# A change to a kernel

A Trainium2 kernel in Tile for eight cores. Each change is traced through the code before it is run; then its result is given, and at the end why.

## The reference

~~~python
import math
import jax, jax.numpy as jnp
from jax import lax
import numpy as np
D_MODEL = 1024
BATCH = 1
SEQ = 512
DEPTH = 1
D_MIX = D_MODEL
D_SSM = D_MIX // 2
D_FNO = D_MIX - D_SSM
SSM_GROUP = 16
N_SSM_GROUPS = D_SSM // SSM_GROUP
SSM_STATE = 64
N_FOURIER_GROUPS = 4
FOURIER_GROUP = D_FNO // N_FOURIER_GROUPS
DT_MIN = 1e-3
DT_MAX = 1e-1
PEER_HEADS = 8
PEER_NKEYS = 128
PEER_EXPERTS = PEER_NKEYS * PEER_NKEYS
PEER_TOPK = 16
PEER_QDIM = 256
PEER_HALF = PEER_QDIM // 2
PEER_BLOCK = 128
RMS_EPS = 1e-6
kernel_name = "hybrid_s5_fnet_peer_encoder_block"
def rmsnorm(x, g):
    xf = x.astype(jnp.float32)
    y = xf * lax.rsqrt(jnp.mean(xf * xf, axis=-1, keepdims=True) + RMS_EPS)
    return (y * g.astype(jnp.float32)).astype(x.dtype)
def _ssm_combine(e_i, e_j):
    a_i, b_i = e_i
    a_j, b_j = e_j
    return a_j * a_i, a_j * b_i + b_j
def s5_scan(u, a_re, a_im, log_step, b_re, b_im, c_re, c_im, reverse):
    f32 = jnp.float32
    lam = lax.complex(a_re.astype(f32), a_im.astype(f32))
    step = jnp.exp(log_step.astype(f32))[:, None]
    lam_bar = jnp.exp(lam * step)
    b = lax.complex(b_re.astype(f32), b_im.astype(f32))
    b_bar = ((lam_bar - 1.0) / lam)[..., None] * b
    c = lax.complex(c_re.astype(f32), c_im.astype(f32))
    bu = jnp.einsum("gpc,bsgc->bsgp", b_bar, u.astype(jnp.complex64))
    a = jnp.broadcast_to(lam_bar, (1, u.shape[1]) + lam_bar.shape)
    _, states = lax.associative_scan(_ssm_combine, (a, bu), axis=1, reverse=reverse)
    return jnp.einsum("gcp,bsgp->bsgc", c, states).real
def token_mixer(h, w_in, ssm_a_re, ssm_a_im, ssm_log_step, ssm_b_re, ssm_b_im,
                ssm_c_re, ssm_c_im, ssm_d, w_glu, w_fourier, w_out):
    bsz, seq, _ = h.shape
    f32 = jnp.float32
    z = h @ w_in
    u = z[..., :D_SSM].astype(f32).reshape(bsz, seq, N_SSM_GROUPS, SSM_GROUP)
    y = (s5_scan(u, ssm_a_re[0], ssm_a_im[0], ssm_log_step[0], ssm_b_re[0], ssm_b_im[0],
                 ssm_c_re[0], ssm_c_im[0], reverse=False)
         + s5_scan(u, ssm_a_re[1], ssm_a_im[1], ssm_log_step[1], ssm_b_re[1], ssm_b_im[1],
                   ssm_c_re[1], ssm_c_im[1], reverse=True)
         + ssm_d.astype(f32) * u)
    y = jax.nn.gelu(y.reshape(bsz, seq, D_SSM), approximate=False)
    y_ssm = (y * jax.nn.sigmoid(y @ w_glu.astype(f32))).astype(h.dtype)
    f = z[..., D_SSM:].astype(f32).reshape(bsz, seq, N_FOURIER_GROUPS, FOURIER_GROUP)
    f = jnp.fft.fft2(f, axes=(1, 3), norm="ortho").real.astype(h.dtype)
    y_fno = jnp.einsum("bsgc,gcd->bsgd", f, w_fourier).reshape(bsz, seq, D_FNO)
    return jnp.concatenate([y_ssm, y_fno], axis=-1) @ w_out
def peer_ffn(h, w_query, sub_keys, expert_u, expert_v):
    bsz, seq, d = h.shape
    tokens = h.reshape(-1, PEER_BLOCK, d)
    def block(xb):
        t = xb.shape[0]
        q = (xb @ w_query).reshape(t, PEER_HEADS, 2, PEER_HALF)
        scores = jnp.einsum("thpd,hpkd->thpk", q, sub_keys).astype(jnp.float32)
        s_val, s_idx = lax.top_k(scores, PEER_TOPK)
        cand = s_val[:, :, 0, :, None] + s_val[:, :, 1, None, :]
        cand_idx = s_idx[:, :, 0, :, None] * PEER_NKEYS + s_idx[:, :, 1, None, :]
        n_cand = PEER_TOPK * PEER_TOPK
        top_val, top_pos = lax.top_k(cand.reshape(t, PEER_HEADS, n_cand), PEER_TOPK)
        expert_idx = jnp.take_along_axis(cand_idx.reshape(t, PEER_HEADS, n_cand), top_pos, axis=-1)
        gate = jax.nn.softmax(top_val, axis=-1)
        u_sel = expert_u[expert_idx]
        v_sel = expert_v[expert_idx]
        pre = jnp.einsum("thkd,td->thk", u_sel, xb).astype(jnp.float32)
        act = (jax.nn.gelu(pre, approximate=False) * gate).astype(xb.dtype)
        return jnp.einsum("thk,thkd->td", act, v_sel)
    return lax.map(block, tokens).reshape(bsz, seq, d)
def setup_float32(seed: int = 0) -> dict:
    key = jax.random.key(0)
    ks = jax.random.split(key, 20)
    nrm = jax.random.normal
    G, P, Cg = N_SSM_GROUPS, SSM_STATE, SSM_GROUP
    n_idx = jnp.arange(P, dtype=jnp.float32)
    x = nrm(ks[0], (BATCH, SEQ, D_MODEL), jnp.float32)
    norm1_g = 1.0 + 0.02 * nrm(ks[1], (DEPTH, D_MODEL), jnp.float32)
    w_in = nrm(ks[2], (DEPTH, D_MODEL, D_MIX), jnp.float32) * D_MODEL ** -0.5
    ssm_a_re = -0.5 + 0.01 * nrm(ks[3], (DEPTH, 2, G, P), jnp.float32)
    ssm_a_im = math.pi * n_idx + 0.01 * nrm(ks[4], (DEPTH, 2, G, P), jnp.float32)
    ssm_log_step = jax.random.uniform(ks[5], (DEPTH, 2, G), jnp.float32,
                                      math.log(DT_MIN), math.log(DT_MAX))
    b_scale = (2.0 * Cg) ** -0.5
    ssm_b_re = nrm(ks[6], (DEPTH, 2, G, P, Cg), jnp.float32) * b_scale
    ssm_b_im = nrm(ks[7], (DEPTH, 2, G, P, Cg), jnp.float32) * b_scale
    c_scale = P ** -0.5
    ssm_c_re = nrm(ks[8], (DEPTH, 2, G, Cg, P), jnp.float32) * c_scale
    ssm_c_im = nrm(ks[9], (DEPTH, 2, G, Cg, P), jnp.float32) * c_scale
    ssm_d = nrm(ks[10], (DEPTH, G, Cg), jnp.float32)
    w_glu = nrm(ks[11], (DEPTH, D_SSM, D_SSM), jnp.float32) * D_SSM ** -0.5
    w_fourier = nrm(ks[12], (DEPTH, N_FOURIER_GROUPS, FOURIER_GROUP, FOURIER_GROUP),
                    jnp.float32) * FOURIER_GROUP ** -0.5
    w_out = nrm(ks[13], (DEPTH, D_MIX, D_MODEL), jnp.float32) * D_MIX ** -0.5
    norm2_g = 1.0 + 0.02 * nrm(ks[14], (DEPTH, D_MODEL), jnp.float32)
    w_query = nrm(ks[15], (DEPTH, D_MODEL, PEER_HEADS * PEER_QDIM), jnp.float32) * D_MODEL ** -0.5
    sub_keys = nrm(ks[16], (DEPTH, PEER_HEADS, 2, PEER_NKEYS, PEER_HALF), jnp.float32) * PEER_HALF ** -0.5
    expert_u = nrm(ks[17], (DEPTH, PEER_EXPERTS, D_MODEL), jnp.float32) * D_MODEL ** -0.5
    expert_v = nrm(ks[18], (DEPTH, PEER_EXPERTS, D_MODEL), jnp.float32) * PEER_HEADS ** -0.5
    final_g = 1.0 + 0.02 * nrm(ks[19], (D_MODEL,), jnp.float32)
    return {"x": x, "norm1_g": norm1_g, "w_in": w_in, "ssm_a_re": ssm_a_re,
            "ssm_a_im": ssm_a_im, "ssm_log_step": ssm_log_step, "ssm_b_re": ssm_b_re,
            "ssm_b_im": ssm_b_im, "ssm_c_re": ssm_c_re, "ssm_c_im": ssm_c_im,
            "ssm_d": ssm_d, "w_glu": w_glu, "w_fourier": w_fourier, "w_out": w_out,
            "norm2_g": norm2_g, "w_query": w_query, "sub_keys": sub_keys,
            "expert_u": expert_u, "expert_v": expert_v, "final_g": final_g}
def reference_float32(x, norm1_g, w_in, ssm_a_re, ssm_a_im, ssm_log_step, ssm_b_re, ssm_b_im,
              ssm_c_re, ssm_c_im, ssm_d, w_glu, w_fourier, w_out, norm2_g, w_query,
              sub_keys, expert_u, expert_v, final_g):
    for layer in range(DEPTH):
        h = rmsnorm(x, norm1_g[layer])
        x = x + token_mixer(h, w_in[layer], ssm_a_re[layer], ssm_a_im[layer],
                            ssm_log_step[layer], ssm_b_re[layer], ssm_b_im[layer],
                            ssm_c_re[layer], ssm_c_im[layer], ssm_d[layer], w_glu[layer],
                            w_fourier[layer], w_out[layer])
        h = rmsnorm(x, norm2_g[layer])
        x = x + peer_ffn(h, w_query[layer], sub_keys[layer], expert_u[layer], expert_v[layer])
    return rmsnorm(x, final_g)
_drawn_inputs = setup_float32
def setup_float32(seed=0):
    import zlib
    import numpy as np
    out = dict(_drawn_inputs(seed))
    spreads = {}
    factors = {'norm1_g': 2.806,
     'ssm_a_re': 64.0,
     'final_g': 8.041,
     'ssm_b_re': 2.685,
     'ssm_b_im': 2.727,
     'ssm_c_re': 2.715,
     'ssm_c_im': 2.677,
     'norm2_g': 4.136}
    for name, (base, spread) in spreads.items():
        noise = np.random.default_rng([zlib.crc32(name.encode()), seed]).standard_normal(out[name].shape)
        drawn = base * np.exp(spread * noise) if base else spread * noise
        out[name] = __import__('jax').numpy.asarray(drawn.astype(out[name].dtype))
    for name, factor in factors.items():
        out[name] = (out[name] * factor).astype(out[name].dtype)
    return out
def setup_inputs():
    return {k: jnp.asarray(v).astype(jnp.bfloat16) for k, v in setup_float32(0).items()}
def reference(**inputs):
    out = reference_float32(**{k: v.astype(jnp.float32) for k, v in inputs.items()})
    return jax.tree.map(lambda v: v.astype(jnp.bfloat16), out)
~~~

## The kernel

This version passes the check below. Parts that the changes do not touch are left out, as marked.

~~~python
import math
import ml_dtypes
import numpy as np
import concourse.bass as bass
from concourse import mybir
A = mybir.AluOpType
AF = mybir.ActivationFunctionType
BF = mybir.dt.bfloat16
F32 = mybir.dt.float32
U32 = mybir.dt.uint32
ET = mybir.EngineType
U16 = mybir.dt.uint16
PSUM = bass.MemoryType.PSUM
G8 = [list(range(8))]
ALL8 = ("core_a", "core_b", "hbm")
MAGIC = 12582912.0
NEG = -3.0e38
SEGS = [(0, 1, 16), (1, 1, 8), (2, 2, 5), (4, 4, 3), (8, 8, 1)]
NCAND = sum(n * m for _, n, m in SEGS)
def input_shard_spec():
    return {
        "ssm_a_re": (None, None, ALL8, None),
# ... lines 23 to 34 left out
    }
def _consts():
    bf = ml_dtypes.bfloat16
    n = np.arange(128)
    cc = np.cos(2 * np.pi * np.outer(n, n) / 128) / 16
    sc = np.sin(2 * np.pi * np.outer(n, n) / 128) / 16
    ew = np.zeros((128, 240))
    ew[np.arange(16), 112 + np.arange(16)] = 1.0
    e4 = (n[None, :] % 4 == n[:, None]).astype(np.float32)
    cbf = np.concatenate([np.eye(128), cc, sc, ew, e4], axis=1).astype(bf)
    tab = np.zeros((128, 4, 2, 257))
    s = np.arange(257)
    for lo in range(2):
        for tau in range(4):
            t = np.arange(64) * 8 + 2 * tau + lo
            ang = 2 * np.pi * (np.outer(t, s) % 512) / 512
            tab[lo * 64:(lo + 1) * 64, tau, 0] = np.cos(ang) / 16
            tab[lo * 64:(lo + 1) * 64, tau, 1] = -np.sin(ang) / 16
    tab = tab.astype(bf)
    kidx = np.zeros((4, 82))
    torder = np.array([0, 2, 4, 6, 1, 3, 5, 7])
    for d in range(2):
        for q in range(2):
            k = np.arange(9) if d == 0 else 8 - np.arange(9)
            w = 7 - torder if d == 0 else torder
            kidx[d * 2 + q] = np.concatenate([k, w, [1], 8 * np.arange(64)])
    kidx = np.broadcast_to(kidx.reshape(1, -1), (128, 328))
    pm = (n[:, None] % 64 == n[None, :] % 64) / 1024.0
    bo = (n[:, None] // 4 == n[None, :] // 4) / 1024.0
    cf = np.concatenate([pm, bo[:, :64]], axis=1).astype(np.float32)
    return cbf, tab, cf, kidx.astype(bf)
def kernel(tc, ins, outs):
    nc = tc.nc
    V, P, S, T = nc.vector, nc.gpsimd, nc.scalar, nc.tensor
    cbf_np, tab_np, cf_np, ck_np = _consts()
    cbf_d = nc.inline_tensor(cbf_np, name="c_bf")
    tab_d = nc.inline_tensor(tab_np, name="c_tab")
    cf_d = nc.inline_tensor(cf_np, name="c_f")
    ck_d = nc.inline_tensor(ck_np, name="c_k")
    x = ins["x"][0]
    out = outs[0][0]
    SIZE = {BF: 2, F32: 4, U32: 4}
    def bc(ap, dim, shape):
        return ap.unsqueeze(dim).to_broadcast(shape)
    def pe_t(o, i, idn):
        T.transpose(o, i, idn)
    with (
# ... lines 82 to 84 left out
        tc.tile_pool(name="ps", bufs=2, space=PSUM) as pp,
        tc.tile_pool(name="dr", bufs=1, space=bass.MemoryType.DRAM) as dp,
        tc.manual_schedule(engines={ET.PE, ET.Activation, ET.DVE, ET.Pool}),
    ):
        def ps_tp():
            return pp.tile([128, 1024], BF, name="tp", tag="tp")
        def ps_mm():
            return pp.tile([128, 512], F32, name="mm", tag="mm")
        def ps_acc(dt=F32):
            return pp.tile([128, 512 if dt == F32 else 1024], dt, name="acc", tag="acc", bufs=4)
        def warm(n):
            w_ = ps_acc()
            for _ in range(n):
                T.matmul(w_[:, 0:512], lhsT=ident, rhs=cbf[:, 0:512], start=True, stop=True)
        class Region:
            def __init__(self, off, size):
                self.off, self.end = off, off + size
                self.cur = off
            def tile(self, name, shape, dt=F32):
                n = SIZE[dt]
                for d in shape[1:]:
                    n *= d
                n = (n + 31) // 32 * 32
                assert self.cur + n <= self.end, (name, self.cur + n - self.end)
                t_ = sp.tile(shape, dt, name=name, offset=self.cur)
                self.cur += n
                return t_
            def sub(self, size):
                r = Region(self.cur, size)
                self.cur += size
                assert self.cur <= self.end
                return r
            def again(self):
                return Region(self.off, self.end - self.off)
        class Exchange:
            def __init__(self, outs_, n=1):
                self.cm = tc.collective(replica_groups=G8, shared_outs=[o[:] for o in outs_], sems=n)
                self.cc, self.outs, self.n = self.cm.__enter__(), outs_, []
            def send(self, dst, src, **kw):
                self.n.append(self.cc.remote_dma_broadcast_einops(
                    dst, src, remote_sem=self.cc.sems[len(self.n)], **kw))
            def close(self):
                for sem, n, o in zip(self.cc.sems, self.n, self.outs):
                    self.cc.wait_inc(sem, n, acquire=[o[:]])
                self.cm.__exit__(None, None, None)
        mem = Region(0, 207 * 1024 + 864)
        K = 1024
        cbf = mem.tile("cbf", [128, 752], BF)
        cf = mem.tile("cf", [128, 192])
        ck = mem.tile("ck", [128, 328], BF)
        ident = cbf[:, 0:128]
        ut_off = mem.cur
        UT = mem.tile("UT", [128, 8, 2048], BF)
        h2T = mem.tile("h2T", [128, 8, 64], BF)
        x2 = mem.tile("x2", [128, 512])
        gfin = mem.tile("gfin", [64, 256], BF)
        mhalf = mem.tile("mhalf", [128, 4])
        kiota = mem.tile("kiota", [128, 128], U32)
        rH, rV, rU, rQ, rS, rW, rG, rT, rX = (
            mem.sub(8 * K), mem.sub(32 * K), mem.sub(32 * K), mem.sub(36 * K), mem.sub(5 * K),
            mem.sub(16 * K), mem.sub(8 * K), mem.sub(8 * K), mem.sub(8 * K))
        rM = mem
        x2d = dp.tile([64, 1024], F32, name="x2d")
        bm = rH.tile("bm", [128, 4, 2, 2, 128], BF)
        cm = rH.tile("cm", [128, 4, 2, 2, 128], BF)
        xT = rV.tile("xT", [128, 4, 8, 128], BF)
        win_s = rV.tile("win_s", [128, 8, 64], BF)
        win_f = rV.tile("win_f", [128, 8, 128], BF)
        winT = rV.tile("winT", [128, 1024], BF)
        W = rV.tile("W", [128, 8, 192], BF)
        rWt = rV.sub(4 * 2304)
        wtmp = [rWt.tile(f"w{i}", [128, 4, 9, 16]) for i in range(4)]
        wc = rV.tile("wc", [128, 4, 2, 8, 16], BF)
        rVa = rV.sub(4 * K + 640)
        rVc = rQ.again()
        U = [rU.tile(f"U{i}", [128, 4, 1024], BF) for i in range(4)]
        wq = rS.tile("wq", [128, 8, 256], BF)
        sk = rS.tile("sk", [128, 2, 128], BF)
        skT = rS.tile("skT", [128, 2, 128], BF)
        wout = rW.tile("wout", [128, 8, 1024], BF)
        wglu = rG.tile("wglu", [64, 8, 512], BF)
        tab = rT.tile("tab", [128, 4, 2, 257], BF)
        mixT = rT.tile("mixT", [128, 8, 64], BF)
        x_sb = rX.tile("x_sb", [128, 4, 1024], BF)
        xown = rM.tile("xown", [128, 512], BF)
        rMr = rM.sub(3 * K + 512)
        rMt = rM.sub(2 * K)
        lsr = rM.tile("lsr", [128, 4], BF)
        are = rM.tile("are", [128, 4], BF)
        aim = rM.tile("aim", [128, 4], BF)
        br = rM.tile("br", [128, 2, 4, 16], BF)
        cl = rM.tile("cl", [128, 2, 2, 64], BF)
        dv = rM.tile("dv", [128, 4], BF)
        grow = rM.tile("grow", [16, 128], BF)
        g12 = rM.tile("g12", [128, 16], BF)
        g1, g2 = g12[:, 0:8], g12[:, 8:16]
        gf4 = rM.tile("gf4", [4, 256], BF)
        wf_raw = rM.tile("wf_raw", [128, 64], BF)
        ztab = rM.tile("ztab", [128, 2])
        for g in range(2):
            src = ins["ssm_log_step"][0].rearrange("d (q g) -> g d q", g=2)[g]
            (nc.scalar, nc.sync)[g].dma_start(
                out=lsr[g * 64:(g + 1) * 64, :].rearrange("p (d q) -> p d q", d=2),
                in_=bc(src, 0, [64, 2, 2]),
            )
        for eng, t_, nm in ((nc.sync, aim, "ssm_a_im"), (nc.gpsimd, are, "ssm_a_re")):
            eng.dma_start(
                out=t_[:].rearrange("p (d q) -> p d q", d=2),
# ... lines 193 to 198 left out
        for ri, nm in ((0, "ssm_b_re"), (1, "ssm_b_im")):
# ... lines 200 to 202 left out
            )
        ex1 = Exchange([mixT])
        xv = x.rearrange("(c tau lo) d -> lo c tau d", tau=4, lo=2)
        def load_x(th_):
            for lo in range(2):
                nc.sync.dma_start(out=x_sb[lo * 64:(lo + 1) * 64, 2 * th_:2 * th_ + 2, :],
                                  in_=xv[lo][:, 2 * th_:2 * th_ + 2, :])
        nc.sync.dma_start(out=cbf[:], in_=cbf_d[:])
        load_x(0)
        for i, nm in enumerate(("norm1_g", "norm2_g")):
            nc.sync.dma_start(out=grow[8 * i:8 * i + 8, :], in_=ins[nm][0].rearrange("(a p) -> a p", p=128))
        pid = nc.sync.partition_id()
        w_in = ins["w_in"][0].rearrange("(a p) c -> p a c", p=128)
        gpair = nc.s_assert_within((pid >> 1) * 128 + 512, 512, 896,
                                   skip_runtime_bounds_check_because="pid < 8")
        nc.sync.dma_start(out=win_f[:], in_=w_in[:, :, bass.ds(gpair, 128)])
        nc.sync.dma_start(out=wf_raw[:], in_=ins["w_fourier"][0, 0])
        nc.sync.dma_start(out=win_s[:], in_=w_in[:, :, bass.ds(pid * 64, 64)])
# ... lines 221 to 228 left out
        def after(dma, inst):
            tc.add_manual_dep(dma.ins, inst.ins.name,
                              mybir.DependencyInfo(mybir.DependencyClass.Sync, mybir.DependencyReason.DATA),
                              reason="keeps the DMA queues free for an exchange")
        def load_u(b, inst=None, i0=0, i1=4):
            for i in range(i0, i1):
                d_ = nc.sync.dma_start(out=U[b][:, i, :], in_=ue[b, i])
                if inst is not None:
                    after(d_, inst)
# ... lines 238 to 251 left out
        def ut(n):
            e, x = n // 2 * 2, n % 2
            tpu_ = ps_acc(BF)
            for a in range(4):
                for i in range(2):
                    pe_t(tpu_[:, (a * 2 + i) * 128:(a * 2 + i + 1) * 128],
                         U[e // 4][:, e % 4 + i, (x * 4 + a) * 128:(x * 4 + a + 1) * 128], ident)
            return lambda evac: evac(out=UT[:, 4 * x:4 * x + 4, e * 128:(e + 2) * 128], in_=tpu_[:].rearrange("p (a k) -> p a k", a=4))
        P.memset(mhalf[:], -0.5)
        epst = rM.tile("epst", [128, 1])
        P.memset(epst[:], 1e-6)
        st = rM.tile("st", [128, 4, 2, 64], BF)
# ... lines 264 to 266 left out
        step = rM.tile("step", [128, 4])
        ar = rM.tile("ar", [128, 4])
        at = rM.tile("at", [128, 4])
        den = rM.tile("den", [128, 2, 4])
        tm = rM.tile("tm", [128, 4])
        ari = rM.tile("ari", [128, 2, 4])
        kix = ck[:].rearrange("p (a k) -> p a k", a=4)
        mag = rM.tile("mag", [128, 4, 20])
        S.activation(step[:], lsr[:], AF.Exp)
        V.tensor_tensor(out=ar[:], in0=are[:], in1=step[:], op=A.mult)
        V.tensor_tensor(out=mag[:], in0=bc(ar[:], 2, [128, 4, 20]), in1=kix[:, :, 0:20], op=A.mult)
        V.scalar_tensor_tensor(out=at[:], in0=aim[:], scalar=1.0 / (2 * math.pi), in1=step[:],
                               op0=A.mult, op1=A.mult)
        S.activation(mag[:], mag[:], AF.Exp)
        S.activation(ztab[:, 1:2], ztab[:, 0:1], AF.Sin)
        def trig(reg, lo_, n):
            an = reg.tile(f"an{n}", [128, 2, 4, n])
            rnd = reg.tile(f"rnd{n}", [128, 2, 4, n])
            return (
                lambda e: e.tensor_tensor(out=an[:, 0], in0=bc(at[:], 2, [128, 4, n]),
                                          in1=kix[:, :, lo_:lo_ + n], op=A.mult),
                lambda e: e.tensor_scalar(out=an[:, 1], in0=an[:, 0], scalar1=0.25, scalar2=None, op0=A.add),
                lambda e: e.tensor_scalar(out=rnd[:], in0=an[:], scalar1=MAGIC, scalar2=MAGIC, op0=A.add,
                                          op1=A.subtract),
                lambda e: e.tensor_tensor(out=an[:], in0=an[:], in1=rnd[:], op=A.subtract),
                lambda dst: S.activation(dst[:], an[:], AF.Sin, scale=6.2831845),
            )
        trs = rM.tile("trs", [128, 2, 4, 18])
        trr = rMr.tile("trr", [128, 2, 4, 64])
# ... lines 296 to 300 left out
        V.tensor_tensor(out=den[:, 0], in0=are[:], in1=are[:], op=A.mult)
        V.tensor_tensor(out=tm[:], in0=aim[:], in1=aim[:], op=A.mult)
        ts_[1](V)
        V.tensor_tensor(out=den[:, 0], in0=den[:, 0], in1=tm[:], op=A.add)
# ... lines 305 to 308 left out
        V.tensor_tensor(out=ari[:, 0], in0=are[:], in1=den[:, 0], op=A.mult)
        V.tensor_tensor(out=ari[:, 1], in0=aim[:], in1=den[:, 0], op=A.mult)
        ss = rM.tile("ss", [128, 4])
        rst = rM.tile("rst", [128, 4])
        junk = rMt.again().tile("junk", [128, 1024], BF)
        def xt(tau, tpx):
            for a in range(8):
                pe_t(tpx[:, a * 128:(a + 1) * 128], x_sb[:, tau, a * 128:(a + 1) * 128], ident)
            return lambda e: e(out=xT[:, tau].rearrange("p a t -> p (a t)"), in_=tpx[:])
        def sq(tau):
            S.activation(junk[:], x_sb[:, tau, :], AF.Square, accum_out=ss[:, tau:tau + 1])
# ... lines 320 to 325 left out
        cw = rM.tile("cw", [128, 128], BF)
# ... lines 327 to 333 left out
        S.copy(out=cw[:], in_=cw_ps[:, 0:128])
        S.copy(out=winT[:, 0:512], in_=tpw[0][:, 0:512])
        xev0(S.copy)
        xev1(S.copy)
        pw = rM.tile("pw", [128, 2, 4, 18])
        npw = rM.tile("npw", [128, 2, 4, 9])
        V.tensor_tensor(out=pw[:, 1], in0=mag[:, :, 0:18], in1=trs[:, 0], op=A.mult)
        V.tensor_tensor(out=pw[:, 0], in0=mag[:, :, 0:18], in1=trs[:, 1], op=A.mult)
        t1 = rM.tile("t1", [128, 4, 4])
        cc_ = rM.tile("cc_", [128, 3, 4])
        V.tensor_tensor(out=t1[:, 1], in0=pw[:, 1, :, 17], in1=ari[:, 1], op=A.mult)
        V.tensor_tensor(out=t1[:, 3], in0=pw[:, 1, :, 17], in1=ari[:, 0], op=A.mult)
        V.scalar_tensor_tensor(out=t1[:, 0], in0=pw[:, 0, :, 17], scalar=-1.0, in1=ari[:, 0], op0=A.add, op1=A.mult)
        V.scalar_tensor_tensor(out=t1[:, 2], in0=pw[:, 0, :, 17], scalar=-1.0, in1=ari[:, 1], op0=A.add, op1=A.mult)
        V.tensor_tensor(out=cc_[:, 0], in0=t1[:, 0], in1=t1[:, 1], op=A.add)
        V.tensor_tensor(out=cc_[:, 2], in0=t1[:, 3], in1=t1[:, 2], op=A.subtract)
        V.tensor_tensor(out=cc_[:, 1], in0=t1[:, 2], in1=t1[:, 3], op=A.subtract)
        bb = rM.tile("bb", [128, 2, 4, 16])
        tb = rM.tile("tb", [128, 2, 4, 16])
        V.tensor_tensor(out=bb[:], in0=br[:], in1=cc_[:, 0].unsqueeze(1).unsqueeze(3).to_broadcast([128, 2, 4, 16]),
                        op=A.mult)
        V.tensor_tensor(out=tb[:], in0=br[:, ::-1], in1=bc(cc_[:, 1:3], 3, [128, 2, 4, 16]), op=A.mult)
        V.tensor_scalar(out=npw[:], in0=pw[:, :, :, 0:9], scalar1=-1.0, scalar2=None, op0=A.mult)
        V.tensor_tensor(out=bb[:], in0=bb[:], in1=tb[:], op=A.add)
        def outer(eng, o, scal, mat, n):
            eng.tensor_tensor(
                out=o, in0=bc(scal, 3, [128, 4, n, 16]), in1=bc(mat, 2, [128, 4, n, 16]), op=A.mult
            )
# ... lines 362 to 366 left out
        V.tensor_copy(out=g12[:], in_=tpg[:, 0:16])
        P.tensor_tensor(out=W[:, :, 0:64], in0=win_s[:], in1=bc(g1, 2, [128, 8, 64]), op=A.mult)
        V.tensor_copy(out=winT[:, 512:1024], in_=tpw[1][:, 0:512])
# ... lines 370 to 374 left out
        V.tensor_tensor(out=wc[:, :, 0], in0=w1, in1=w2, op=A.subtract)
        tr_[2](V)
        V.tensor_copy(out=cl[:, :, 1, :], in_=cl[:, :, 0, :])
# ... lines 378 to 385 left out
        xev2(V.tensor_copy)
        rVb = rVa.again()
        csel = rVb.tile("csel", [128, 2, 4, 16])
        for g in range(2):
# ... lines 390 to 393 left out
            )
        V.tensor_tensor(out=wc[:, :, 1], in0=w3, in1=w4, op=A.add)
        xev3(V.tensor_copy)
        sq(2)
        sq(3)
        V.tensor_scalar(out=rst[:], in0=ss[:], scalar1=1.0 / 1024, scalar2=1e-6, op0=A.mult, op1=A.add)
        clm = rVb.tile("clm", [128, 4, 2, 9, 16], BF)
        rV2 = Region(rQ.off + 8 * K, 9 * K)
        v1, v2, v3, v4 = [rV2.tile(f"v{i}", [128, 4, 9, 16]) for i in range(4)]
        outer(P, v3[:], npw[:, 1], csel[:, 0], 9)
        P.tensor_tensor(out=rst[:], in0=rst[:], in1=mhalf[:], op=A.pow)
        outer(P, v4[:], npw[:, 0], csel[:, 1], 9)
        P.tensor_tensor(out=clm[:, :, 1], in0=v3[:], in1=v4[:], op=A.add)
        tr_[3](V)
        zs = rM.tile("zs", [128, 2, 2, 4, 16], BF)
        zc = rM.tile("zc", [128, 4, 128], BF)
        zps = [ps_mm(), ps_mm()]
        def z(tau):
            zp = zps[tau // 2][:, (tau % 2) * 192:(tau % 2) * 192 + 192]
            for a in range(8):
                T.matmul(zp, lhsT=xT[:, tau, a, :], rhs=W[:, a, :], start=a == 0, stop=a == 7)
        def zev(tau):
            zp = zps[tau // 2][:, (tau % 2) * 192:(tau % 2) * 192 + 192]
            V.tensor_scalar(out=zs[:, :, :, tau, :], in0=zp[:, 0:64].rearrange("p (q g c) -> p q g c", q=2, g=2),
                            scalar1=rst[:, tau:tau + 1], scalar2=None, op0=A.mult)
        def zcev(tau):
            zp = zps[tau // 2][:, (tau % 2) * 192:(tau % 2) * 192 + 192]
            S.activation(zc[:, tau, :], zp[:, 64:192], AF.Copy, scale=rst[:, tau:tau + 1])
        def bmt(g):
            tpp = ps_tp()
            sl = slice(g * 64, (g + 1) * 64)
            for i in range(16):
                dq, ri, lo = i // 4, (i // 2) % 2, i % 2
                pe_t(tpp[sl, i * 64:(i + 1) * 64],
                     wc[sl, dq, ri, lo * 4:lo * 4 + 4, :].rearrange("p t c -> p (t c)"), ident[sl, sl])
            src = tpp[sl, :].rearrange("p (a k) -> p a k", k=64)
            dst = bm[sl, :, :, :, sl].rearrange("p a r l k -> p (a r l) k")
            S.copy(out=dst, in_=src)
        z(0)
        z(1)
# ... lines 434 to 446 left out
        S.activation(ztab[:, 1:2], ztab[:, 0:1], AF.Gelu)
        ut(0)(S.copy)
        cosr = trr[:, 1]
        sinr = trr[:, 0]
        rXa = rX.again()
        p1, p2, ws, rbc = [rXa.tile(nm, [128, 4, 2, 64]) for nm in ("p1", "p2", "ws", "rbc")]
        tpu = ps_tp()
# ... lines 454 to 456 left out
        uT = rM.tile("uT", [128, 2, 2, 64], BF)
        V.tensor_copy(out=uT[:].rearrange("p q l c -> p (q l c)"), in_=tpu[:, 0:256])
        P.tensor_tensor(out=clm[:, :, 0], in0=v1[:], in1=v2[:], op=A.subtract)
        P.tensor_copy(out=rbc[:].rearrange("p a r n -> p a (r n)"), in_=bc(mag[:, :, 19], 2, [128, 4, 128]))
        P.memset(rbc[:, :, :, 0:1], 0.0)
        bbh = rM.tile("bbh", [128, 2, 4, 16], BF)
        V.tensor_copy(out=bbh[:], in_=bb[:])
        dgd = rM.tile("dgd", [128, 2, 16], BF)
        for g in range(2):
            d64, d16 = slice(g * 64, g * 64 + 64), slice(g * 64, g * 64 + 16)
            V.tensor_tensor(out=dgd[d64], in0=bc(ident[d64, d16], 1, [64, 2, 16]),
                            in1=bc(dv[d64].rearrange("p (q g) -> p g q", g=2)[:, g], 2, [64, 2, 16]), op=A.mult)
        zn = rM.tile("zn", [128, 4, 64], BF)
        V.tensor_scalar(out=zn[:], in0=zc[:, :, 64:128], scalar1=-1.0, scalar2=None, op0=A.mult)
        xps = ps_mm()
        for d in range(2):
            for q in range(2):
                for ri in range(2):
                    dq = 2 * d + q
                    o = xps[:, (dq * 2 + ri) * 64:(dq * 2 + ri) * 64 + 64]
                    for lo in range(2):
                        r = uT[:, q, lo, :] if d == 0 else uT[:, q, lo, ::-1]
                        T.matmul(o, lhsT=bm[:, dq, ri, lo, :], rhs=r, start=lo == 0, stop=lo == 1)
        fps = ps_mm()
        def four(tau):
            for cs in range(2):
                T.matmul(fps[64:128, 0:257], lhsT=zc[:, tau, cs * 64:(cs + 1) * 64], rhs=tab[:, tau, cs, :],
                         start=tau == 0 and cs == 0, stop=False)
                T.matmul(fps[64:128, 257:512], lhsT=zn[:, tau, :] if cs else zc[:, tau, 0:64],
                         rhs=tab[:, tau, cs, 255:0:-1], start=False, stop=tau == 3 and cs == 1)
        four(0)
        kps = [ps_acc(), ps_acc()]
        for g in range(4):
            q, g2_ = g % 2, g // 2
# ... lines 491 to 493 left out
            def lh(d, ri):
                return bbh[sl, ri, 2 * d + q, :]
            def rh(d, ri, k0, k1):
                return clm[sl, 2 * d + q, ri, k0:k1, :].rearrange("p k c -> p (k c)")
            o = kps[g2_][0:16, q * 256:q * 256 + 240]
            for ri in range(2):
# ... lines 500 to 502 left out
            d16 = slice(g2_ * 64, g2_ * 64 + 16)
            T.matmul(o[:, 112:128], lhsT=ident[sl, d16], rhs=dgd[sl, q, :], start=True, stop=False)
            for ri in range(2):
                T.matmul(o[:, 112:128], lhsT=lh(0, ri), rhs=rh(0, ri, 0, 1), start=False, stop=False)
                T.matmul(o[:, 112:128], lhsT=lh(1, ri), rhs=rh(1, ri, 8, 9), start=False, stop=ri == 1)
        kb = rVb.tile("kb", [16, 4, 240], BF)
        for g in range(2):
            S.copy(out=kb[:, 2 * g:2 * g + 2], in_=kps[g][0:16, :].rearrange("p (q l) -> p q l", q=2)[:, :, 0:240])
            if g == 0:
                ut1(S.copy)
        for g in range(2):
            for d in range(2):
                k0 = 1 - d
                P.tensor_copy(
                    cm[g * 64:(g + 1) * 64, 2 * d:2 * d + 2, :, g, :],
                    clm[g * 64:(g + 1) * 64, 2 * d:2 * d + 2, :, k0:k0 + 8, :].rearrange(
                        "p q r k c -> p q r (k c)"))
        rWm = rWt.again()
        ysb = rWm.tile("ysb", [64, 8, 4, 16], BF)
        mix = rWm.tile("mix", [128, 8, 64], BF)
        tt_ = rMt.again().tile("tt_", [128, 2, 2, 2, 128], BF)
        tps = [ps_acc(), ps_acc()]
        for g in range(2):
            for q in range(2):
                for lo in range(2):
                    col = (lo * 2 + g) * 128
                    for tau in range(4):
                        blk = g * 4 + tau
                        w0 = (7 - 2 * tau - lo) * 16
                        T.matmul(tps[q][:, col:col + 128],
                                 lhsT=cbf[0:16, 384 + 112 - blk * 16:384 + 240 - blk * 16],
                                 rhs=kb[:, 2 * g + q, w0:w0 + 128],
                                 start=tau == 0, stop=tau == 3)
        for q in range(2):
            S.copy(out=tt_[:, q].rearrange("p l g k -> p (l g k)"), in_=tps[q][:])
        xv4 = xps[:].rearrange("p (a r n) -> p a r n", a=4, r=2)
        cosb = bc(cosr, 2, [128, 4, 2, 64])
        V.tensor_tensor(out=p1[:], in0=xv4, in1=cosb, op=A.mult)
        V.tensor_tensor(out=p2[:, :, 0, :], in0=xv4[:, :, 1, :], in1=sinr, op=A.mult)
        V.scalar_tensor_tensor(out=p2[:, :, 1, :], in0=xv4[:, :, 0, :], scalar=-1.0, in1=sinr,
                               op0=A.mult, op1=A.mult)
        V.tensor_tensor(out=p1[:], in0=p1[:], in1=p2[:], op=A.add)
        V.tensor_tensor_scan(out=ws[:].rearrange("p a r n -> p (a r n)"),
                             data0=rbc[:].rearrange("p a r n -> p (a r n)"),
                             data1=p1[:].rearrange("p a r n -> p (a r n)"),
                             initial=0.0, op0=A.mult, op1=A.add)
        q1 = p1
        q2 = p2
        V.tensor_tensor(out=q1[:], in0=ws[:], in1=cosb, op=A.mult)
        V.scalar_tensor_tensor(out=q2[:, :, 0, :], in0=ws[:, :, 1, :], scalar=-1.0, in1=sinr,
                               op0=A.mult, op1=A.mult)
        P.tensor_tensor(out=q2[:, :, 1, :], in0=ws[:, :, 0, :], in1=sinr, op=A.mult)
        V.tensor_tensor(out=st[:, 0:2, :, 1:64].rearrange("p a r n -> p (a r) n"),
                        in0=q1[:, 0:2, :, 0:63].rearrange("p a r n -> p (a r) n"),
                        in1=q2[:, 0:2, :, 0:63].rearrange("p a r n -> p (a r) n"), op=A.add)
        V.tensor_tensor(out=st[:, 2:4, :, 62::-1].rearrange("p a r n -> p (a r) n"),
                        in0=q1[:, 2:4, :, 0:63].rearrange("p a r n -> p (a r) n"),
                        in1=q2[:, 2:4, :, 0:63].rearrange("p a r n -> p (a r) n"), op=A.add)
# ... lines 561 to 582 left out
        S.copy(out=mixv[:, :, :, 0:4], in_=tpy[0][0:64, 0:256].rearrange("p (t s c) -> p s c t", t=4, s=8))
# ... lines 584 to 588 left out
        h2x = [rHa.tile(f"h2x{i}", [128, 8, 4, 64], BF) for i in range(2)]
        def h2a(a):
            return h2x[a % 4 // 2][:, :, a // 4 * 2 + a % 2, :]
# ... lines 592 to 595 left out
        after(nc.sync.dma_start(out=wq[:], in_=ins["w_query"][0].rearrange("(a p) c -> p a c", p=128)), e1dep)
        after(nc.sync.dma_start(out=sk[:], in_=ins["sub_keys"][0, 0].rearrange("b k d -> k b d")), e1dep)
# ... lines 598 to 601 left out
        sg = rMr2.tile("sg", [128, 4, 64], BF)
        y2 = rMr2.tile("y2", [128, 4, 64], BF)
        f2 = rMr2.tile("f2", [128, 4, 64], BF)
# ... lines 605 to 614 left out
        V.tensor_scalar(out=sg[:], in0=sg[:], scalar1=0.5, scalar2=0.5, op0=A.mult, op1=A.add)
        V.tensor_tensor(out=y2[:], in0=sg[:], in1=y2[:], op=A.mult)
        ops = [ps_mm(), ps_acc()]
        def proj(src, c0, nh):
            for j in range(4):
                for dh in range(2):
                    n0 = dh * 512 + nh * 256
                    T.matmul(ops[nh][dh * 64:(dh + 1) * 64, 0:256], lhsT=src[:, j, :],
                             rhs=wout[:, c0 + j, n0:n0 + 256], start=c0 + j == 4, stop=c0 + j == 3)
# ... lines 624 to 627 left out
        s2 = rM.tile("s2", [128, 2])
        jk2 = rMr2.tile("jk2", [128, 512], BF)
# ... lines 630 to 637 left out
        r2 = rM.tile("r2", [128, 1])
        V.tensor_scalar(out=r2[:], in0=sps[:, 0:1], scalar1=1e-6, scalar2=None, op0=A.add)
# ... lines 640 to 642 left out
        h2n = rMr2.tile("h2n", [128, 512], BF)
        h2Tv = h2T[:].rearrange("p (i h j) t -> p i h j t", i=2, h=2)
        V.tensor_scalar(out=h2n[:], in0=x2[:], scalar1=r2[:], scalar2=None, op0=A.mult)
# ... lines 646 to 658 left out
        KT = rLt.tile("KT", [128, 3, 64], BF)
# ... lines 660 to 664 left out
        Vs = Region(rV.off, 32 * K).tile("Vs", [128, 16, 1024], BF)
# ... lines 666 to 671 left out
        V.tensor_copy(out=skT[:].rearrange("p b k -> p (b k)"), in_=tps_[:, 0:256])
        gfp = ps_mm()
        T.matmul(gfp[0:64, 0:256], lhsT=cbf[0:4, 624:688], rhs=gf4[:], start=True, stop=True)
        S.copy(out=gfin[:], in_=gfp[0:64, 0:256])
        qT = rX.again().tile("qT", [128, 2, 512], BF)
# ... lines 677 to 683 left out
        V.tensor_copy(out=qT[:, 0, :], in_=qps[0][:])
        S.copy(out=qT[:, 1, :], in_=qps[1][:])
# ... lines 686 to 692 left out
        iot = rS.again().tile("iot", [128, 128, 16], BF)
# ... lines 694 to 696 left out
        ga = rUa.tile("ga", [128, 16, 512], BF)
        def pre_mm(e):
            pps = ps_acc() if e in (4, 5) else ps_mm()
            for a in range(8):
                T.matmul(pps[:].rearrange("p (r t) -> p r t", r=8), lhsT=UT[:, a, e * 128:(e + 1) * 128],
                         rhs=h2a(a), start=a == 0, stop=a == 7)
            return lambda: S.activation(ga[:, e, :], pps[:], AF.Gelu)
        def pre(e):
            pre_mm(e)()
        def lt(name, shape, dt=F32):
            return rLt.tile(name, shape, dt)
        E = lt("E", [128, 8, 128])
        M = lt("M", [128, 4, 2, 16])
        E2 = lt("E2", [128, 8, 128])
        for half in range(2):
            V.scalar_tensor_tensor(
# ... lines 713 to 715 left out
                op0=A.bitwise_and, op1=A.bitwise_or)
        def top16(n, dst, src, tmp, low):
            for i in range(n):
                V.max(dst(i)[:, 0:8], src(i))
            for i in range(n):
                V.match_replace(tmp(i), dst(i)[:, 0:8], src(i), low)
            for i in range(n):
                V.max(dst(i)[:, 8:16], tmp(i))
# ... lines 724 to 728 left out
        C = lt("C", [128, 4, NCAND])
        C2 = lt("C2", [128, 4, NCAND])
        PL = lt("PL", [128, 4, NCAND], U32)
        V.tensor_scalar(out=iu[:], in0=M[:, :, 0, :].bitcast(U32), scalar1=127, scalar2=22,
                        op0=A.bitwise_and, op1=A.logical_shift_left)
        V.tensor_scalar(out=ju[:], in0=M[:, :, 1, :].bitcast(U32), scalar1=127, scalar2=15,
                        op0=A.bitwise_and, op1=A.logical_shift_left)
        V.tensor_scalar(out=iu[:], in0=iu[:], scalar1=1 << 29, scalar2=None, op0=A.bitwise_or)
# ... lines 737 to 746 left out
        TT = lt("TT", [128, 4, 16])
# ... lines 748 to 753 left out
        V.tensor_tensor(out=dd[:], in0=C[:], in1=TT[:, :, 0:1].to_broadcast(cs_), op=A.subtract)
# ... lines 755 to 761 left out
        V.tensor_tensor(out=mk[:], in0=C[:], in1=TT[:, :, 15:16].to_broadcast(cs_), op=A.is_ge)
        V.tensor_tensor(out=dn[:], in0=th[:], in1=mk[:], op=A.mult)
        Z = lt("Z", [128, 4])
        V.tensor_reduce(out=Z[:], in_=dn[:], axis=mybir.AxisListType.X, op=A.add)
        V.reciprocal(Z[:], Z[:])
        gb = lt("gb", cs_, BF)
        V.tensor_tensor(out=gb[:], in0=dn[:], in1=bc(Z[:], 2, cs_), op=A.mult)
        gu = lt("gu", cs_, U32)
        V.tensor_copy(out=gu[:], in_=gb[:].bitcast(U16))
        V.tensor_tensor(out=PL[:], in0=PL[:], in1=gu[:], op=A.bitwise_or)
        PM = lt("PM", cs_)
        V.tensor_tensor(out=PM[:], in0=PL[:].bitcast(F32), in1=mk[:], op=A.mult)
        L = lt("L", [128, 4, 16])
# ... lines 775 to 786 left out
        KL = lt("KL", [16, 8, 3, 64], BF)
# ... lines 788 to 802 left out
        act = rUa.tile("act", [128, 4, 16, 128], BF)
        rQa = rQ.again()
        rXb = rX.again()
        ob2 = [lt("ob0", [128, 128, 16], BF), lt("ob1", [128, 128, 16], BF)]
        oa = rX.again().tile("oa", [128, 128, 16], BF)
        og = [Region(rX.off + 4 * K, 4 * K).tile("og0", [128, 128, 16], BF), rQa.tile("og1", [128, 128, 16], BF)]
        shp = [128, 128, 16]
        gr = [rQa.tile(f"gr{k}", [128, 8, 256], BF) for k in range(4)]
        exg = Exchange([gr[0]])
        gs_ = [rQa.tile(f"gs{k}", [128, 128, 16], BF) for k in range(4)]
        def hot(k):
            ob = ob2[k % 2]
            ts = slice(k * 16, (k + 1) * 16)
            V.tensor_tensor(out=ob[:], in0=bc(KT[:, 1, ts], 1, shp), in1=iot[:], op=A.is_equal)
            V.tensor_tensor(out=oa[:], in0=bc(KT[:, 0, ts], 1, shp), in1=iot[:], op=A.is_equal)
            V.tensor_tensor(out=og[k % 2][:], in0=oa[:], in1=bc(KT[:, 2, ts], 1, shp), op=A.mult)
        def gmm(k, half):
            ob = ob2[k % 2]
            for t4 in (half, 2 + half):
                if t4 < 2:
                    gp = ps_acc()[:].rearrange("p (t i) -> p t i", t=4)
                else:
                    gp = pp.tile([128, 4, 128], F32, name="gp", tag="tp")[:]
                for t in range(4):
                    T.matmul(gp[:, t, :], lhsT=ob[:, :, t4 * 4 + t], rhs=og[k % 2][:, :, t4 * 4 + t],
                             start=True, stop=True)
                S.copy(out=gs_[k][:, :, t4 * 4:t4 * 4 + 4], in_=gp.rearrange("p t i -> p i t"))
        def gsend(k):
            nonlocal exg
            exg.send(gr[k][:], gs_[k][:].rearrange("p (s i) t -> p s (i t)", s=8), rearrange="R p S f -> S p R f")
            exg.close()
            if k < 3:
                exg = Exchange([gr[k + 1]])
        def gate_mul(k, e4):
            es = slice(e4 * 4, e4 * 4 + 4)
            V.tensor_tensor(
                out=act[:, k, es].rearrange("p i (r t) -> p i r t", r=8),
                in0=ga[:, es].rearrange("p i (r t) -> p i r t", r=8)[:, :, :, k * 16:(k + 1) * 16],
                in1=gr[k][:].rearrange("p r (i t) -> p i r t", i=16)[:, es], op=A.mult)
        def gates(k):
            gmm(k, 0)
            gmm(k, 1)
            gsend(k)
# ... lines 846 to 859 left out
        for k in range(4):
            for e4 in range(4):
                gate_mul(k, e4)
        rR = rMr.again()
        rE = Region(ut_off, 32 * K)
        parts = [rE.tile(f"part{k}", [128, 1024], BF) for k in range(4)]
        fo_all = [rE.tile(f"fo{k}", [64, 8, 256], BF) for k in range(4)]
        x2f = rE.tile("x2f", [64, 4, 256])
        rF = [rE.sub(1600), rE.sub(1600)]
        red = [rR.tile(f"red{k}", [64, 256], BF) for k in range(4)]
        nc.sync.dma_start(out=x2f[:], in_=x2d[:].rearrange("(k h) (a n) -> (h a) k n", h=16, n=256))
        def vmm(k, vps, e0, e1):
            for e in range(e0, e1):
                for dh in range(2):
                    T.matmul(vps[dh][:], lhsT=act[:, k, e, :],
                             rhs=Vs[:, e, dh * 512:(dh + 1) * 512], start=e == 0, stop=e == 15)
        def reduce_out(k, vps):
            part = parts[k]
            S.copy(out=part[:, 0:512], in_=vps[0][:])
            V.tensor_copy(out=part[:, 512:1024], in_=vps[1][:])
            with tc.collective(replica_groups=G8, shared_outs=[red[k][:]], shared_ins=[part[:]], sems=1) as cc:
                (sem,) = cc.sems
                n = cc.remote_dma_broadcast_einops(
                    red[k][:], part[:], remote_sem=sem, reduce="R (S h) (a n) -> S (h a) n",
                    op=A.add, sizes={"h": 16, "a": 4})
                cc.wait_inc(sem, n, acquire=[red[k][:]], acquire_for_writing=[part[:]])
        def final(k):
            sm = rF[k % 2].again()
            xo = sm.tile(f"xo{k}", [64, 256], F32)
            s3 = sm.tile(f"s3{k}", [64, 1], F32)
            r3 = sm.tile(f"r3{k}", [64, 1], F32)
            fo = sm.tile(f"fo_{k}", [64, 256], BF)
            V.tensor_tensor(out=xo[:], in0=x2f[:, k, :], in1=red[k][:], op=A.add)
            V.scalar_tensor_tensor(out=fo[:], in0=xo[:], scalar=1.0, in1=xo[:], op0=A.mult, op1=A.mult,
                                   accum_out=s3[:])
            fps_ = ps_mm()
            T.matmul(fps_[0:64, 0:1], lhsT=cf[0:64, 128:192], rhs=s3[:], start=True, stop=True)
            S.activation(r3[:], fps_[0:64, 0:1], AF.Sqrt, bias=epst[0:64, :])
            V.reciprocal(r3[:], r3[:])
            V.scalar_tensor_tensor(out=fo[:], in0=xo[:], scalar=r3[:], in1=gfin[:], op0=A.mult, op1=A.mult)
            ag.send(fo_all[k][:], fo[:], repeat="R p f -> S p R f")
            ag.close()
            nc.sync.dma_start(
                out=out.rearrange("(r k h) (a n) -> k (h a) r n", r=8, k=4, n=256)[k], in_=fo_all[k][:])
        S.activation(ztab[:, 1:2], ztab[:, 0:1], AF.Sqrt)
        for k in range(4):
            vps = [ps_acc(), ps_acc()]
            vmm(k, vps, 0, 11)
            if k:
                final(k - 1)
            vmm(k, vps, 11, 16)
            reduce_out(k, vps)
            ag = Exchange([fo_all[k]])
        final(3)
~~~

## The check

Each version is built for the chip and then run in the instruction-level simulator with its race detector on. The run must end, and the outputs must be finite and agree with the reference within bounds. A version can fail by a data race, a semaphore race, a deadlock, NaN or inf, wrong values, a read of memory that it has not written, or a refusal by the build. The simulator fills memory that was never written with NaN and refuses most reads of bytes that still belong to an earlier tile. Tile gives a tile its slot at its first write; tiles of one tag take their slots in the order in which the code first writes them, while other ready work may be reordered; a deadlock over slots is found when the kernel is built.

## Change 1, to the kernel above

~~~diff
--- before.py
+++ after.py
@@ -41,7 +41,9 @@
     ew = np.zeros((128, 240))
     ew[np.arange(16), 112 + np.arange(16)] = 1.0
     e4 = (n[None, :] % 4 == n[:, None]).astype(np.float32)
-    cbf = np.concatenate([np.eye(128), cc, sc, ew, e4], axis=1).astype(bf)
+    rs = np.zeros((128, 112))
+    rs[n, 48 + n % 16] = 1.0
+    cbf = np.concatenate([np.eye(128), cc, sc, ew, e4, rs], axis=1).astype(bf)
     tab = np.zeros((128, 4, 2, 257))
     s = np.arange(257)
     for lo in range(2):
@@ -61,7 +63,7 @@
     kidx = np.broadcast_to(kidx.reshape(1, -1), (128, 328))
     pm = (n[:, None] % 64 == n[None, :] % 64) / 1024.0
     bo = (n[:, None] // 4 == n[None, :] // 4) / 1024.0
-    cf = np.concatenate([pm, bo[:, :64]], axis=1).astype(np.float32)
+    cf = np.concatenate([pm, bo], axis=1).astype(np.float32)
     return cbf, tab, cf, kidx.astype(bf)
 def kernel(tc, ins, outs):
     nc = tc.nc
@@ -129,8 +131,8 @@
                 self.cm.__exit__(None, None, None)
         mem = Region(0, 207 * 1024 + 864)
         K = 1024
-        cbf = mem.tile("cbf", [128, 752], BF)
-        cf = mem.tile("cf", [128, 192])
+        cbf = mem.tile("cbf", [128, 864], BF)
+        cf = mem.tile("cf", [128, 256])
         ck = mem.tile("ck", [128, 328], BF)
         ident = cbf[:, 0:128]
         ut_off = mem.cur
@@ -466,7 +468,7 @@
             d64, d16 = slice(g * 64, g * 64 + 64), slice(g * 64, g * 64 + 16)
             V.tensor_tensor(out=dgd[d64], in0=bc(ident[d64, d16], 1, [64, 2, 16]),
                             in1=bc(dv[d64].rearrange("p (q g) -> p g q", g=2)[:, g], 2, [64, 2, 16]), op=A.mult)
-        zn = rM.tile("zn", [128, 4, 64], BF)
+        zn = rT.tile("zn", [128, 4, 64], BF)
         V.tensor_scalar(out=zn[:], in0=zc[:, :, 64:128], scalar1=-1.0, scalar2=None, op0=A.mult)
         xps = ps_mm()
         for d in range(2):
@@ -883,31 +885,72 @@
                     red[k][:], part[:], remote_sem=sem, reduce="R (S h) (a n) -> S (h a) n",
                     op=A.add, sizes={"h": 16, "a": 4})
                 cc.wait_inc(sem, n, acquire=[red[k][:]], acquire_for_writing=[part[:]])
-        def final(k):
+        def final(k, src):
             sm = rF[k % 2].again()
             xo = sm.tile(f"xo{k}", [64, 256], F32)
-            s3 = sm.tile(f"s3{k}", [64, 1], F32)
             r3 = sm.tile(f"r3{k}", [64, 1], F32)
             fo = sm.tile(f"fo_{k}", [64, 256], BF)
-            V.tensor_tensor(out=xo[:], in0=x2f[:, k, :], in1=red[k][:], op=A.add)
+            xadd = V.tensor_tensor(out=xo[:], in0=x2f[:, k, :], in1=src, op=A.add)
             V.scalar_tensor_tensor(out=fo[:], in0=xo[:], scalar=1.0, in1=xo[:], op0=A.mult, op1=A.mult,
-                                   accum_out=s3[:])
+                                   accum_out=s3s[k][0:64, :])
             fps_ = ps_mm()
-            T.matmul(fps_[0:64, 0:1], lhsT=cf[0:64, 128:192], rhs=s3[:], start=True, stop=True)
+            T.matmul(fps_[:, 0:1], lhsT=cf[:, 128:256], rhs=s3s[k][:], start=True, stop=True)
             S.activation(r3[:], fps_[0:64, 0:1], AF.Sqrt, bias=epst[0:64, :])
             V.reciprocal(r3[:], r3[:])
             V.scalar_tensor_tensor(out=fo[:], in0=xo[:], scalar=r3[:], in1=gfin[:], op0=A.mult, op1=A.mult)
-            ag.send(fo_all[k][:], fo[:], repeat="R p f -> S p R f")
-            ag.close()
-            nc.sync.dma_start(
+            return fo, xadd
+        def store(k):
+            return nc.sync.dma_start(
                 out=out.rearrange("(r k h) (a n) -> k (h a) r n", r=8, k=4, n=256)[k], in_=fo_all[k][:])
         S.activation(ztab[:, 1:2], ztab[:, 0:1], AF.Sqrt)
+        s3s = [rR.tile(f"s3{k}", [128, 1], F32) for k in range(4)]
         for k in range(4):
+            V.memset(s3s[k][:], 0.0)
+        for k in range(3):
             vps = [ps_acc(), ps_acc()]
             vmm(k, vps, 0, 11)
             if k:
-                final(k - 1)
+                fo, _ = final(k - 1, red[k - 1][:])
+                ag.send(fo_all[k - 1][:], fo[:], repeat="R p f -> S p R f")
+                ag.close()
+                store(k - 1)
             vmm(k, vps, 11, 16)
             reduce_out(k, vps)
-            ag = Exchange([fo_all[k]])
-        final(3)
+            if k < 2:
+                ag = Exchange([fo_all[k]])
+        rHr = rH.again()
+        rv = [rHr.tile("rv0", [128, 768], BF), rHr.tile("rv1", [128, 256], BF)]
+        ex3 = Exchange([rv[0], fo_all[2], rv[1]], 3)
+        part = parts[3]
+        vps = [ps_acc(), ps_acc(), ps_mm()]
+        cols = [(0, 512), (512, 768), (768, 1024)]
+        def vcol(q, e0, e1):
+            c0, c1 = cols[q]
+            for e in range(e0, e1):
+                T.matmul(vps[q][:, 0:c1 - c0], lhsT=act[:, 3, e, :], rhs=Vs[:, e, c0:c1],
+                         start=e == 0, stop=e == 15)
+        def vout(q, cp):
+            cp(out=part[:, cols[q][0]:cols[q][1]], in_=vps[q][:, 0:cols[q][1] - cols[q][0]])
+        vcol(0, 0, 16)
+        vout(0, S.copy)
+        vcol(1, 0, 6)
+        fo, _ = final(2, red[2][:])
+        vcol(1, 6, 16)
+        vout(1, S.copy)
+        vcol(2, 0, 16)
+        vout(2, V.tensor_copy)
+        a2a = dict(rearrange="R (S h) f -> S (R h) f", sizes={"S": 8})
+        ex3.send(rv[0][:], part[:, 0:768], **a2a)
+        ex3.send(fo_all[2][:], fo[:], repeat="R p f -> S p R f")
+        ex3.send(rv[1][:], part[:, 768:1024], **a2a)
+        ex3.close()
+        ag = Exchange([fo_all[3]])
+        yps_ = ps_acc()
+        for a in range(4):
+            T.matmul(yps_[0:64, 0:256], lhsT=cbf[:, 800 - a * 16:864 - a * 16],
+                     rhs=rv[0][:, a * 256:(a + 1) * 256] if a < 3 else rv[1][:], start=a == 0, stop=a == 3)
+        fo, xadd = final(3, yps_[0:64, 0:256])
+        after(store(2), xadd)
+        ag.send(fo_all[3][:], fo[:], repeat="R p f -> S p R f")
+        ag.close()
+        store(3)
~~~

### Trace

1. The hunks, in order.
   - `_consts`: appends `rs` (112 columns) to `cbf` and widens the `bo` part of `cf` to 128 columns.
   - Tiles: `cbf` grows 752 to 864 columns, `cf` 192 to 256.
   - `zn` moves from `rM` to `rT`.
   - `final(k, src)`: its addend becomes an argument, its sum goes to `s3s[k]`, the matmul is 128 by 128, and it returns `fo, xadd`. The send and close move to the caller, the output DMA to `store`.
   - Tail: `s3s` tiles with memsets, a loop over k = 0..2, and a separate k = 3 path with `rv`, `ex3` (three semaphores), `vcol`/`vout` and a PE sum into `yps_`.

2. Space. `cbf` goes from 1504 to 1728 bytes (+224) and `cf` from 768 to 1024 (+256), all multiples of 32. Moving `zn` takes 512 bytes out of `rM`, so `mem` ends 32 bytes lower than before. Ahead of the old `zn` position the cursor is 480 bytes higher, but 512 bytes had to fit there already. In `rT`: `tab` is 4*2*257*2 = 4112, padded to 4128; `mixT` is 1024; `zn` is 512. The sum is 5664 of 8192. Whether an omitted line takes more from `rT` cannot be seen. `rR` holds four `red` of 512 and four `s3s` of 32, 2176 of 3584. `rv` takes 1536 + 512 of the 8192 in `rH`. Everything printed fits.

3. Does `zn` keep its producer and readers? `V.tensor_scalar(out=zn[:], ...)` precedes `four(tau)` in the code, and `zn` lies past `mixT`, so the incoming exchange into `mixT` does not touch it. Tile draws the dependency from writer to matmul.

4. Does the wider statistic matmul read unwritten bytes? `rhs=s3s[k][:]` covers 128 partitions. `V.memset(s3s[k][:], 0.0)` writes all of them, then `accum_out=s3s[k][0:64, :]` overwrites the lower half. `bo` row n is nonzero only at columns m with m//4 == n//4, so outputs 0..63 take only rows 0..63. The old s3 was never initialised, so the accumulator output replaces rather than adds. Output `fps_[:, 0:1]` fits one bank. This is sound.

5. Exchange sequence. At k = 0, `reduce_out(0)` closes its collective and then `ag` opens on `fo_all[0]`; at k = 1 it is sent and closed before `reduce_out(1)`, and `ag` opens on `fo_all[1]`; at k = 2 that one closes, `reduce_out(2)` runs, and `k < 2` fails, so none is open. Then `ex3` opens with n = 3.
   Inside `send`, `sems[len(self.n)]` is evaluated before the append, so the indices are 0, 1, 2. `close` zips these with outs `rv[0], fo_all[2], rv[1]`, the same order as the sends. Each semaphore has one sender group and one wait, so no increment can satisfy the wrong wait.
   After the close, `ag` opens on `fo_all[3]`, and is sent and closed before `store(3)`.

6. Can a peer write `rv` too early? The `rH` bytes held `bm`, `cm` and `h2x`. The last printed readers of `h2x` are the `pre_mm` matmuls, before `gate_mul`. `Exchange` names `rv` as shared outs when entered, so their bytes are taken over there, and `close` acquires them before the PE reads. `part` is fully written by three `vout` copies (0:512, 512:768, 768:1024) before the sends that read 0:768 and 768:1024.

7. PSUM. Tags tp 2, mm 2 and acc 4 give eight banks. The k = 3 path holds two acc tiles and one mm tile; `final(2)` takes another mm tile. `vps[2]` is created before that `fps_` but first written after it, in `vcol(2, 0, 16)`, so slots are granted in code order and nothing waits on a later release. `yps_` is a further acc, with earlier accs evacuated by `reduce_out` copies. Each `vcol` group has its own bank, starts at e == 0 and stops at e == 15: for q = 1 the split 0..5 and 6..15 covers all sixteen. No group shares a bank, so no `start` clears another's bits, which the Trainium skill (PSUM) says a first matmul does over the whole bank in its quadrants.

8. Operand rules for `final(3, yps_[0:64, 0:256])`: `in0` is `x2f` in SBUF and `in1` is PSUM. The Trainium skill (PSUM) allows a VectorE instruction one PSUM tensor input, and this has one. `after(store(2), xadd)` makes the DMA wait for an add already issued, as `load_u` uses the helper, so no cycle forms.

9. Which output rows does the PE sum fill? The columns of `cbf` are 128 + 128 + 128 = 384, ew to 624, e4 to 752, rs to 864. `rs[n, 48 + n % 16] = 1.0` sits at `cbf` column 800 + n % 16. With slice `800 - a*16 : 864 - a*16`, output row m satisfies 800 - 16a + m = 800 + n % 16, so m = 16a + n % 16. The slice starts are 800, 784, 768, 752 and the last end is 864, all inside the tile.
   The exchange `"R (S h) f -> S (R h) f"` with S = 8 gives h = 16 and puts sender R's row h at partition 16R + h, so n % 16 = h. The sum over R is right, and chunk a of 256 columns lands in rows 16a + h.

10. Which rows does the consumer expect? `x2f` is loaded by `"(k h) (a n) -> (h a) k n"`, so its row is 4h + a. The replaced path used `reduce="R (S h) (a n) -> S (h a) n"`, also 4h + a. `bo` groups n//4, meaning four chunks of one token h. `store` writes `"... -> k (h a) r n"`, again 4h + a. Could a remap hide elsewhere? `final` adds `src` straight to `x2f[:, k, :]` row for row, and `x2f` is unchanged, so none does.

11. Real numbers. For h = 1, a = 0, the sum lands in row 1; `x2f` row 1 is h = 0, a = 1. For h = 0, a = 1 it lands in row 16, which is h = 4, a = 0. For h = 15, a = 3 it is row 63 in both layouts, and row 0 agrees too. Rows agree only where 16a + h = 4h + a, or 5a = h: h = 0, 5, 10, 15 with a = 0, 1, 2, 3. Sixty of 64 rows receive another token's or another chunk's PEER output.

12. Is the error large enough? The last quarter of each core's tokens is affected. `expert_v` has a spread of 8^-0.5, eight heads add, and `norm2_g` scaled by 4.136 makes the gelu inputs several units wide, so the PEER term is comparable with the residual or larger. Permuting it changes those outputs at full size, and the norm's sum of squares too. All values stay finite: `rv` is written whole and every matmul operand is defined.

13. Weighing. Buffers, semaphores, banks and operands close in steps 2 to 8. The row layout (a h) out of the `rs` matrix against (h a) in `x2f`, `bo` and `store` is certain on every schedule and stops nothing from running. The forecast is a completed run with finite, wrong outputs for the k = 3 tokens.

Verdict before the run: it gives wrong values (chance of passing: 3 in 100).

### Result

The version gave wrong values.

~~~text
AssertionError: relative error 4.005443e-01 > 2e-2
assert 0.40054431229543824 < 0.02
~~~

## Trying a fix

Steps 9 to 11 found it: the PE sum writes row 16a + h, while `x2f`, `bo` and `store` use 4h + a. The message's 4.005443e-01 against 2e-2 fits 60 of 64 rows mismatched for k = 3. The selector and its slice must supply 4h + a.

~~~diff
--- before.py
+++ after.py
@@ -43,5 +43,5 @@
     e4 = (n[None, :] % 4 == n[:, None]).astype(np.float32)
     rs = np.zeros((128, 112))
-    rs[n, 48 + n % 16] = 1.0
+    rs[n, 48 + 4 * (n % 16)] = 1.0
     cbf = np.concatenate([np.eye(128), cc, sc, ew, e4, rs], axis=1).astype(bf)
     tab = np.zeros((128, 4, 2, 257))
@@ -948,5 +948,5 @@
         yps_ = ps_acc()
         for a in range(4):
-            T.matmul(yps_[0:64, 0:256], lhsT=cbf[:, 800 - a * 16:864 - a * 16],
+                T.matmul(yps_[0:64, 0:256], lhsT=cbf[:, 800 - a:864 - a],
                      rhs=rv[0][:, a * 256:(a + 1) * 256] if a < 3 else rv[1][:], start=a == 0, stop=a == 3)
         fo, xadd = final(3, yps_[0:64, 0:256])
~~~

The ones sit at `cbf` column 800 + 4h, at most 860, and the slice starts at 800 - a, so output row m is 4h + a, each of 64 rows once. Slices span columns 797 to 863, inside `rs`. Shapes, dependencies and space stay as before. The remaining risk is a second value fault that the first one hid, which the matching exchange layout and `bo` make unlikely. Chance of passing: 93 in 100.

The patched version passed the check.

The run confirms that with rows 4h + a the outputs meet the bound, and shows no second fault; the patched version was not run on a chip. The patch cures the fault and gives nothing up: the split exchange, the three column groups and the PE sum stay. Its two hunks work only together, and no run tested either alone.

## Why change 1 failed

The deciding rule is that both operands of the add in `final` must share one row layout, and it comes from the code alone. Before the change, `reduce="R (S h) (a n) -> S (h a) n"` delivered that layout by itself; the plain exchange leaves the order to the selection matrix. `gfin` uses the same order. A chip would compute the same wrong rows.

The trace in hindsight. The forecast was right, and by the real cause. Steps 9 to 11 decided it, and they hold. Step 10 could have added `gfin`, which row m takes from chunk m % 4. Step 6 rests on left-out lines: the region behind `h2x` and the calls of `pre_mm` are not all printed. Step 12 estimated the size of the error, and the result confirms that it is far over the bound. The patched version keeps the rest of the change (`rv`, `ex3`, `s3s`, `zn` in `rT`), so the simulator accepted those.

To carry over. When a change replaces a reducing exchange with a plain exchange plus a matmul against a selection matrix, compute the output row for a general (h, a) and compare it with the row order of the operand it is added to; the corner rows alone can agree.
